# A change to a kernel

A Trainium2 kernel in raw Bass. Each change is traced through the code before it is run; then its result is given, and at the end why.

## The inputs

From the reference program:

~~~python
D_MODEL = 1024
BATCH = 1
SEQ = 512
DEPTH = 1
HEAD_DIM = 64
MIX_WIDTH = D_MODEL
ATTN_WIDTH = MIX_WIDTH // 2
ATTN_Q_HEADS = ATTN_WIDTH // HEAD_DIM
ATTN_KV_HEADS = 2
KV_WIDTH = ATTN_KV_HEADS * HEAD_DIM
WINDOW = 128
ATTN_BLOCK = 128
RWKV_WIDTH = MIX_WIDTH // 4
RWKV_HEADS = RWKV_WIDTH // HEAD_DIM
DECAY_LORA = 64
ICLR_LORA = 64
RWKV_LN_EPS = 64e-5
GLA_VAL_WIDTH = MIX_WIDTH // 4
GLA_HEADS = 4
GLA_VAL_DIM = GLA_VAL_WIDTH // GLA_HEADS
GLA_KEY_WIDTH = GLA_VAL_WIDTH // 2
GLA_KEY_DIM = GLA_KEY_WIDTH // GLA_HEADS
GLA_GATE_LORA = 16
GLA_GATE_NORMALIZER = 16.0
GLA_CHUNK = 64
IN_SPLITS = (ATTN_WIDTH, KV_WIDTH, KV_WIDTH, ATTN_WIDTH,
             3 * RWKV_WIDTH, RWKV_WIDTH,
             GLA_KEY_WIDTH, GLA_KEY_WIDTH, GLA_VAL_WIDTH, GLA_VAL_WIDTH)
IN_WIDTH = 2 * ATTN_WIDTH + 2 * KV_WIDTH + 4 * RWKV_WIDTH + 2 * GLA_KEY_WIDTH + 2 * GLA_VAL_WIDTH
NORM_EPS = 1e-6
DEPTH_2 = 2
N_META = 16
BLOCK_Q = 128
ROPE_THETA = 10000.0
RMS_EPS = 1e-6
def setup_inputs(seed=0):
    out = dict(first_inputs(seed))
    for name, value in second_inputs(seed + 1).items():
        if name != "x":
            out[name + "_2"] = value
    return out
def setup_inputs(seed=0):
    import zlib
    import numpy as np
    out = dict(_drawn_inputs(seed))
    spreads = {}
    factors = {'attn_sinks': 4.357,
     'rwkv_mu_w': 8.0,
     'rwkv_a0': 4.001,
     'rwkv_k_k': 5.165,
     'rwkv_k_a': 2.887,
     'rwkv_ln_w': 3.394,
     'rwkv_ln_b': 4.687,
     'gla_gk_b': 3.448,
     'gla_norm_w': 3.373,
     'da_lambda_q1_2': 8.0,
     'da_subln_2': 3.265,
     'dsa_norm_2': 4.327,
     'dsa_idx_k_norm_2': 5.623,
     'ffn_norm_2': 2.877,
     'ffn_conv_b_2': 2.923}
    for name, (base, spread) in spreads.items():
        noise = np.random.default_rng([zlib.crc32(name.encode()), seed]).standard_normal(out[name].shape)
        drawn = base * np.exp(spread * noise) if base else spread * noise
        out[name] = __import__('jax').numpy.asarray(drawn.astype(out[name].dtype))
    for name, factor in factors.items():
        out[name] = (out[name] * factor).astype(out[name].dtype)
    return out
~~~

## The kernel

This version passes the check below. Parts that the changes do not touch are left out, as marked.

~~~python
import math
from contextlib import ExitStack
import numpy as np
from concourse import mybir
P = 128
D = 1024
KT = D // P
T1 = 512
META = 16
T2 = T1 + META
HALF = T2 // 2
KEEP = META - 4
# ... lines 13 to 18 left out
SPLIT = 2
BIG = 1e30
# ... lines 21 to 33 left out
N_ADA = 16
# ... lines 35 to 41 left out
S_IN1 = N_ADA
# ... lines 43 to 54 left out
def build(nc, ins, out_t):
# ... lines 56 to 62 left out
    def sb(name, shape, dt=F32):
        return ctx.enter_context(nc.sbuf_tensor(name, shape, dt))
    def sem(name):
        return ctx.enter_context(nc.semaphore(name))
# ... lines 67 to 78 left out
    psum = ctx.enter_context(nc.psum_tensor("banks", [P, 8, 512], F32))
# ... lines 80 to 88 left out
    small = sb("small", [P, 64])
# ... lines 90 to 99 left out
    ARENA = 31040
    arena = first.enter_context(nc.sbuf_tensor("arena", [P, ARENA], F32))
# ... lines 102 to 109 left out
        def take(self, *dims):
            n = int(np.prod(dims))
            v = self.base[:, self.at:self.at + n]
            self.at += n
            assert self.at <= self.size, (self.at, self.size)
            names = "abcd"[:len(dims)]
            if len(dims) == 1:
                return v
            return v.rearrange("p (" + " ".join(names) + ") -> p " + " ".join(names), **dict(zip(names[:-1], dims[:-1])))
    def col(name, i=0, n=1):
        a = COL[name][0] + i
        return cols[:, a:a + n]
    c1 = Carve(arena, ARENA)
# ... lines 123 to 127 left out
    mix = c1.take(8, T1)
# ... lines 129 to 134 left out
    sg = c1.take(2, T1)
    asig = c1.take(2, T1)
    front = c1.at
    gq = c1.take(T1)
    gk = c1.take(T1)
    gv = c1.take(2, T1)
    gz = c1.take(T1)
    low = c1.take(T1)
    glow = c1.take(T1)
    att_at = c1.at
    q1 = c1.take(4, T1)
    k1 = c1.take(T1)
    v1 = c1.take(T1)
    p1 = c1.take(2, 2, 256)
    pt1 = c1.take(2, 4 * P)
# ... lines 150 to 155 stand in the diff
    gk1_w = arena[:, c1.at:c1.at + KT * 32].rearrange("p (k m) -> p k m", k=KT)
    lora1 = arena[:, lora1_at:c1.at + KT * 32]
    dmix = c1.take(T1)
    cond = c1.take(D)
    gate_w = c1.take(D)
    h1_tail_at = c1.at
    c1.take(4, T1)
    cg = Carve(arena[:, att_at:ARENA], ARENA - att_at)
    g_b = norm_tmp[:, 0:T1]
    g_d = cg.take(2, T1)
    g_ql = cg.take(2, T1 // 2)
    g_sq = cg.take(2, T1)
    g_cols = cg.take(16)
    g_kl = cg.take(2, T1)
    g_vt = cg.take(4, 256)
# ... lines 171 to 177 stand in the diff
    g_kd = ch.take(T1)
    g_o = ch.take(2, T1)
    cr = Carve(arena[:, front:ARENA], ARENA - front)
# ... lines 181 to 185 left out
    cr.at = max(cr.at, g_end)
# ... lines 187 to 191 left out
    r_zr = r_e_flat[:, 0:4 * T1].rearrange("p (q m t) -> p m q t", q=2, m=16)
    r_z2 = r_e_flat[:, 4 * T1:6 * T1].rearrange("p (m t) -> p m t", m=16)
# ... lines 194 to 200 stand in the diff
    r_mt = r_n[:, 0, :, :]
    r_s = r_n[:, 1, :, :]
# ... lines 203 to 212 left out
    glamask = first.enter_context(nc.sbuf_tensor("glamask", [P, 7, T1 // 2], U8))
    diagmask = first.enter_context(nc.sbuf_tensor("diagmask", [P, P], U8))
    gblock = first.enter_context(nc.sbuf_tensor("gblock", [P, 256], F32))
    reset64 = first.enter_context(nc.sbuf_tensor("reset64", [P, T1], F32))
# ... lines 217 to 219 left out
    class Overlay:
        def __init__(self):
            self.at = 0
        def take(self, name, at, dims):
            if at > self.at:
                rounded.enter_context(nc.sbuf_tensor("ahead_of_" + name, [P, at - self.at], F32))
            self.at = at + int(np.prod(dims))
            return rounded.enter_context(nc.sbuf_tensor(name, [P, *dims], F32R))
    over = Overlay()
    mix_r = over.take("mix_r", mix_at, (KT, T1))
# ... lines 230 to 259 left out
    cb.at = ARENA2 - 8 * 2 * T2 - 5 * 1024
# ... lines 261 to 285 left out
    heads_out.enter_context(nc.sbuf_tensor("ahead_of_o_lo", [P, 2 * T2], F32))
    o_lo = heads_out.enter_context(nc.sbuf_tensor("o_lo", [P, KT, T2], F32R))
    heads_out.enter_context(nc.sbuf_tensor("ahead_of_o_hi", [P, ARENA2 - 8 * 2 * T2 - 10 * T2], F32))
# ... lines 289 to 291 left out
    third.enter_context(nc.sbuf_tensor("tables_again", [P, 2 * T2], F32))
# ... lines 293 to 307 left out
    lo_summed = [sem(f"lo_summed{r}") for r in range(W_RING)]
    names = """once_dve once_pe once_act r_sums r_pointwise r_inputs r_norm_pe r_norm_dve r_norm_act slot_used params_in x_in consts_in meta_in out_stored dve_step act_step
# ... lines 310 to 316 stand in the diff
            rope_in rope_read rope_done v_ch v_tr v_tok a_sc a_max a_exp a_prob a_tr a_pt a_pv a_o
            hd_sq hd_sum hd_var hd_std hd_tr o_last_tr o_last_hi o_last hd_done res_done u_evac conv_done silu_done a_ready
            w_hi_done w_split_d w_negated sq_used x_hi o_hi o_split prod_done a_hi_done final_done y_sum
                    i_sc i_relu i_acc sel_done sel_spread q_last""".split()
    scattered = [sem(f"scattered{i}") for i in range(2)]
    S = {n: sem(n) for n in names}
# ... lines 323 to 334 left out
    ALONE = 17
# ... lines 336 to 366 left out
    def eye64(n):
        return rmask[:, 256:320].rearrange("p (a m) -> p a m", a=1).to_broadcast([P, n, 64])
# ... lines 369 to 378 stand in the diff
        return v.rearrange("p (n a w) -> p n a w", a=2, w=1 << lv)[:, :, late, :]
# ... lines 380 to 421 left out
        hd, n = DA_UNITS[v]
# ... lines 423 to 464 left out
        mm = nc.tensor.matmul
# ... lines 466 to 472 left out
        def both(g, w, x, j, k, first, last, parts=ALL):
# ... lines 474 to 484 left out
        def project(s0, groups, v, free, after=None, parts=ALL, between=None, parts_of=None, pair_of=lambda g: g):
# ... lines 486 to 930 left out
    def act_block2(act, st):
        A = nc.scalar.activation
# ... lines 933 to 935 left out
        def ahead(n):
            weight_high(act, n + W_RING - 1)
# ... lines 938 to 1110 left out
        st.link(A(k_inv, k_inv, ACT.Ln, bias=eps_col))
        A(k_inv, k_inv, ACT.Exp, scale=-0.5).then_inc(S["once_act"], 1)
# ... lines 1113 to 1150 left out
    def weight_low(ve, n):
        ve.wait_ge(S["w_hi_done"], n - S_SPLIT + 1)
        nc.vector.tensor_tensor(ring_lo(n), ring_slot(n), ring_hi(n).bitcast(F32), ALU.subtract).then_inc(S["w_split_d"], 1)
    def vector_block2(ve, st):
        V = nc.vector
# ... lines 1156 to 1254 left out
        def da_attention():
# ... lines 1256 to 1278 left out
            def scale(hd):
# ... lines 1280 to 1285 left out
            def low(j):
# ... lines 1287 to 1317 left out
        def dsa_soft(v):
# ... lines 1319 to 1322 left out
            if p is None:
                V.tensor_tensor_reduce(out=halves(dsa_prob(v, 0)), in0=psum[:, 2 * (v % 2):2 * (v % 2) + 2, 0:HALF], in1=halves(sel[:, 3, :]),
                                       scale=-0.125, scalar=BIG, op0=ALU.add, op1=ALU.min, accum_out=stat[:, v % 4, 0:1]).then_inc(S["a_max"], 2)
# ... lines 1326 to 1433 left out
        st.did(V.scalar_tensor_tensor(out=cosT, in0=cosT, scalar=-0.125, in1=rs[:, :], op0=ALU.mult, op1=ALU.mult))
        st.link(V.scalar_tensor_tensor(out=sinT, in0=sinT, scalar=-0.125, in1=rs[:, :], op0=ALU.mult, op1=ALU.mult))
# ... lines 1436 to 1454 left out
        V.scalar_tensor_tensor(out=k_inv, in0=bank(6), scalar=1.0 / P, in1=k_rs, op0=ALU.mult, op1=ALU.mult).then_inc(S["once_dve"], 1)
# ... lines 1456 to 1498 left out
        taken = 0
# ... lines 1500 to 1531 left out
        last = KT - 1
# ... lines 1533 to 1607 left out
    def _(pe):
        mm = nc.tensor.matmul
# ... lines 1610 to 1643 left out
        def free_bank(n):
            if n == ALONE or n == ALONE + 1:
                pe.wait_ge(S["in1_evac"], n - 4)
            elif n > ALONE:
                pe.wait_ge(S["in1_evac"], n - 1)
            elif n >= 8:
                pe.wait_ge(S["in1_evac"], n - 7)
# ... lines 1651 to 1677 left out
        pe.wait_ge(S["in1_evac"], 2)
        pe.wait_ge(S["c_in"], 32)
        for j in range(5):
            free_bank(8 + j)
            mm(bank((8 + j) % 8), lora2[:, j, :], (low if j < 4 else glow), start=True, stop=True).then_inc(S["lora_done"], 1)
        for g in range(7, 11):
            in1(g + 6, g)
        def v1_transposes():
            pe.wait_ge(S["in1_evac"], ALONE - 1)
            pe.wait_ge(S["tables_in"], 32)
            for t in range(4):
                last = nc.tensor.transpose(psum[:, 7, t * P:(t + 1) * P], v1[:, t * P:(t + 1) * P], ident[:, :])
            last.then_inc(S["v1_trans"], 1)
        v1_transposes()
        units = [(n, g) for n in range(4) for g in range(4)]
        def s1_scores(u):
            n, g = units[u]
            lo = max(0, n - 1) * P
            w = (n + 1) * P - lo
            if u >= 2:
                pe.wait_ge(S["s1_soft"], u - 1)
            else:
                pe.wait_ge(S["in1_evac"], ALONE)
            for s in range(2):
                r = slice(64 * s, 64 * s + 64)
# ... lines 1703 to 1715 left out
        def s1_values(u):
# ... lines 1717 to 1721 left out
            if u >= 1:
                pe.wait_ge(S["s1_out"], u)
# ... lines 1724 to 1728 left out
            last.then_inc(S["s1_pv"], 1)
# ... lines 1730 to 1747 left out
        def spread_columns(out, src):
            for n in range(4):
                for s in range(2):
# ... lines 1751 to 1779 stand in the diff
            if c >= 2:
                pe.wait_ge(S["g_ost"], c - 1)
            t = slice(c * P, (c + 1) * P)
            for j in range(2):
# ... lines 1784 to 1786 left out
                for q in range(2):
# ... lines 1788 to 1800 stand in the diff
        last.then_inc(S["g_tr"], 1)
        pe.wait_ge(S["g_trc"], 3)
# ... lines 1803 to 1822 stand in the diff
        for j in range(2):
            pe.wait_ge(S["g_osq"], j + 1)
            column_sums(psum[:, 6 + j, 0:8], g_o_sq(j)).then_inc(S["g_osum"], 1)
        def both_heads(out, lhs, rhs, start=True, stop=True):
            for s in range(2):
                r = slice(64 * s, 64 * s + 64)
                last = mm(out(s), lhs[r], rhs[r], start=start, stop=stop)
            return last
        def products(m):
            o = 256 * (m % 2)
            both_heads(lambda s: psum[64 * s:64 * s + 64, m // 2, o:o + P], r_z1[:, m, :], r_zr[:, m, :, :])
# ... lines 1834 to 1846 stand in the diff
        for m in range(12, 16):
# ... lines 1848 to 1885 left out
        for lv in range(6):
# ... lines 1887 to 1948 left out
        for i in range(2):
            pe.wait_ge(S["r_ysb"], i + 1)
            mm(r_bank(i, 1), bones, sg[:, i, :], start=True, stop=True).then_inc(S["r_norm_pe"], 1)
# ... lines 1952 to 1974 left out
    def _(pool):
        g = nc.gpsimd
        g.memset(zb[:, :, 0:1], 0.0).then_inc(S["zeroed"], 1)
        def g_distance(lv):
            n = T1 // (2 << lv)
            e, b = g_e(lv), g_b.rearrange("p (n w) -> p n w", w=2 << lv)
            edge = b[:, :, (1 << lv) - 1:1 << lv].to_broadcast([P, n, 1 << lv])
            g.tensor_tensor(g_half(e, lv, 1), b[:, :, 1 << lv:2 << lv], edge, ALU.subtract)
# ... lines 1983 to 1998 stand in the diff
                    pool.wait_ge(S["r_masked"], 4 * i + 4)
# ... lines 2000 to 2003 left out
                g.tensor_tensor(items(r_n[:, lv % 2], i), items(r_pr, i)[:, :, 0, :], lvlmask[:, lv:lv + 1, :].to_broadcast([P, 8, 64]),
# ... lines 2005 to 2007 left out
    def _(act):
        A = nc.scalar.activation
# ... lines 2010 to 2020 left out
        A(rs[:, 0:T1], rs[:, 0:T1], ACT.Exp, scale=-0.5).then_inc(S["norm_std"], 1)
        for q in range(4):
            act.wait_ge(S["slot_used"], 4 * q + 4)
            A(ada_row[:, q, :], psum[:, 2 + q, :], ACT.Copy).then_inc(S["ada_copied"], 1)
        for k in range(KT):
            act.wait_ge(S["hn_ready"], k + 1)
            A(h1_hi(k), h1[:, k, 1:T1 + 1], ACT.Copy).then_inc(S["x_hi"], 1)
        weight_high(act, S_SPLIT)
        weight_high(act, S_SPLIT + 1)
        def take(item):
            if item == 1:
                act.wait_ge(S["slot_used"], S_SPLIT)
            elif item < 8 and item != 0:
                act.wait_ge(S["slot_used"], S_IN1 + item)
            elif item == 0:
                act.wait_ge(S["lora_done"], 1)
            elif item < 13:
                act.wait_ge(S["lora_done"], 2 + item - 8)
            else:
                act.wait_ge(S["slot_used"], S_IN1 + item - 6 + 1)
            return in_bank(item)
        def evac(dst, item, func=ACT.Copy, part=slice(0, P), **kw):
            return A(dst, in_bank(item)[part], func, **kw)
        def ahead(g):
            act.wait_ge(S["slot_used"], S_IN1 + g + 1)
            weight_high(act, S_IN1 + g + SPLIT)
        done = S["in1_evac"]
        take(0)
        evac(low[0:64, :], 0, ACT.Tanh, slice(0, 64))
        evac(low[64:P, :], 0, part=slice(64, P)).then_inc(done, 1)
        take(1)
        evac(glow, 1).then_inc(done, 1)
        for j in range(4):
            ahead(1 + j)
            take(2 + j)
            evac(q1[:, j, :], 2 + j).then_inc(done, 1)
        ahead(5)
        take(6)
        evac(k1, 6).then_inc(done, 1)
        ahead(6)
        take(7)
        evac(v1, 7).then_inc(done, 1)
        for j in range(2):
            take(8 + j)
            evac(sg[:, j, :], 8 + j, ACT.Sigmoid, bias=col("w0", j)).then_inc(done, 1)
        for j in range(2):
            take(10 + j)
# ... lines 2068 to 2073 stand in the diff
            evac(agate[:, j, :], 13 + j, ACT.Silu).then_inc(done, 1)
            if j == 0:
                act.wait_ge(S["g_absz"], 1)
                st.link(A(norm_tmp[:, 0:T1], norm_tmp[:, 0:T1], ACT.Exp))
                A(norm_tmp[:, 0:T1], norm_tmp[:, 0:T1], ACT.Ln, bias=1.0).then_inc(S["g_ln"], 1)
        act.wait_ge(S["v1_trans"], 1)
        A(v1tok, psum[:, 7, 0:512].rearrange("p (a b) -> p a b", a=4), ACT.Copy).then_inc(S["v1_tok"], 1)
        def s1_exp(u):
            n, g = divmod(u, 4)
            w = 256 if n else P
            act.wait_ge(S["s1_soft"], u + 1)
            o = 24 + 8 * (u % 2)
            for s in range(2):
                A(p1[:, u % 2, s, 0:w], p1[:, u % 2, s, 0:w], ACT.Exp, bias=small[:, o + 2 + s:o + 3 + s],
                  accum_out=small[:, o + 4 + s:o + 5 + s])
            A(small[:, o + 6:o + 8], small[:, o + 6:o + 8], ACT.Exp).then_inc(S["s1_exp"], 1)
        def s1_copy(u):
            n, g = divmod(u, 4)
            w = 4 * P if n else 2 * P
            act.wait_ge(S["s1_trans"], u + 1)
            if u >= 2:
                act.wait_ge(S["s1_pv"], u - 1)
            A(pt1[:, u % 2, 0:w], psum[:, 6, 0:w], ACT.Copy).then_inc(S["s1_pt"], 1)
        LATE = ([(zb[:, j, 1:T1 + 1], 1.0) for j in range(6)] + [(gq, 32.0 ** -0.5), (gk, 1.0)] + [(gv[:, j, :], 1.0) for j in range(2)]
# ... lines 2098 to 2106 stand in the diff
        act.wait_ge(S["cond_in"], 16)
        A(cond, cond, ACT.Silu).then_inc(S["c_silu"], 1)
# ... lines 2109 to 2121 stand in the diff
            taken += 1
        act.wait_ge(S["g_cum"], 2)
        A(g_d[:, 1, :], g_d[:, 1, :], ACT.Exp, scale=1.0 / 16).then_inc(S["g_exp"], 1)
        A(g_d[:, 0, :], g_b, ACT.Exp, scale=1.0 / 16).then_inc(S["g_exp"], 1)
        for j in range(2):
            act.wait_ge(S["g_tr"], j + 1)
# ... lines 2128 to 2153 stand in the diff
            A(g_o[:, 0:2, c * P:(c + 1) * P], psum[:, c % 2, 0:2 * P].rearrange("p (j t) -> p j t", j=2), ACT.Copy).then_inc(S["g_ost"], 1)
        act.wait_ge(S["g_ost"], 4)
        for j in range(2):
            A(g_o_sq(j), g_o[:, j, :], ACT.Square).then_inc(S["g_osq"], 1)
        for j in range(2):
            act.wait_ge(S["g_ovar"], j + 1)
            A(g_cols[:, 8 * j:8 * j + 8], g_cols[:, 8 * j:8 * j + 8], ACT.Sqrt).then_inc(S["g_osq"], 1)
        def r_tokens(k):
            act.wait_ge(S["r_tokps"], k + 1)
            m = 2 * TURNS[k]
            A(r_tok[:, m:m + 2, :, :], psum[:, 4 * (k % 2) + 3, :].rearrange("p (u q m) -> p u q m", u=2, q=4), ACT.Copy).then_inc(S["r_toksb"], 1)
        def r_copy(dst, i, b, **kw):
            return A(items(dst, i), r_bank(i, b).rearrange("p (u m) -> p u m", u=8), ACT.Copy, **kw)
        for lv in range(6):
# ... lines 2168 to 2176 left out
        for i in range(2):
            act.wait_ge(S["r_wps"], 2 + 2 * i + 2)
            r_copy(r_wt, i, 1, scale=-1.0).then_inc(S["r_wsb"], 1)
            act.wait_ge(S["r_ups"], i + 1)
            r_copy(r_ub, i, 3).then_inc(S["r_usb"], 1)
        def out_high(k):
            A(mix_hi(k), mix[:, k, :], ACT.Copy).then_inc(S["x_hi"], 1)
        for i in range(2):
            act.wait_ge(S["r_yps"], i + 1)
            A(sg[:, i, :], r_bank(i, 2), ACT.Copy).then_inc(S["r_ysb"], 1)
        act.wait_ge(S["s1_out"], 16)
        out_high(0)
        out_high(1)
        for i in range(2):
            act.wait_ge(S["r_norm_dve"], i + 1)
            A(r_bon[:, i, :], sg[:, i, :], ACT.Square).then_inc(S["r_norm_act"], 1)
# ... lines 2193 to 2197 left out
        act.wait_ge(S["g_done"], 2)
# ... lines 2199 to 2220 left out
    def _(ve):
        V = nc.vector
# ... lines 2223 to 2232 left out
        for q in range(4):
# ... lines 2234 to 2240 left out
            if q:
                ve.wait_ge(S["hn_ready"], k)
                for j in (k - 2, k - 1):
                    V.tensor_tensor(zb_d(j), h1[:, j, 0:T1], h1[:, j, 1:T1 + 1], ALU.subtract).then_inc(S["shift_diff"], 1)
        ve.wait_ge(S["hn_ready"], KT)
        for k in range(KT - 2, KT):
            V.tensor_tensor(zb_d(k), h1[:, k, 0:T1], h1[:, k, 1:T1 + 1], ALU.subtract).then_inc(S["shift_diff"], 1)
        ve.wait_ge(S["lora_in"], 16)
        for k in range(KT):
            V.tensor_scalar(loraW[:, k, 0:64], loraW[:, k, 0:64], col("mu_w", k), None, ALU.mult)
            V.tensor_scalar(loraW[:, k, 64:P], loraW[:, k, 64:P], col("mu_a", k), None, ALU.mult).then_inc(S["lora_scaled"], 1)
# ... lines 2252 to 2254 left out
        for k in range(KT):
            ve.wait_ge(S["x_hi"], k + 1)
            V.tensor_tensor(h1_lo(k), h1[:, k, 1:T1 + 1], h1_hi(k).bitcast(F32), ALU.subtract).then_inc(S["hn_ready"], 1)
        weight_low(ve, S_SPLIT + 1)
        ve.wait_ge(S["zeroed"], 1)
        def token_mix(j):
            ve.wait_ge(S["in1_evac"], ALONE + 1 + j)
# ... lines 2262 to 2264 left out
        def gate_sum(j):
            ve.wait_ge(S["c_silu"], 2)
            ve.wait_ge(S["gate_in"], 16 * (j + 1))
            if j:
                ve.wait_ge(S["gate_used"], j)
            V.tensor_tensor_reduce(out=gate_w, in0=gate_w, in1=cond, scale=1.0, scalar=0.0,
                                   op0=ALU.mult, op1=ALU.add, accum_out=ada[:, N_ADA + j:N_ADA + j + 1]).then_inc(S["gate_used"], 1)
        for g in range(1, 7):
            weight_low(ve, S_IN1 + g + SPLIT)
        ve.wait_ge(S["in1_evac"], 13)
        V.scalar_tensor_tensor(out=norm_tmp[:, 0:T1], in0=gz, scalar=-1.0, in1=gz, op0=ALU.mult, op1=ALU.min).then_inc(S["g_absz"], 1)
        weight_low(ve, S_IN1 + 7 + SPLIT)
        ve.wait_ge(S["g_ln"], 1)
        st.link(V.scalar_tensor_tensor(out=gz, in0=gz, scalar=0.0, in1=norm_tmp[:, 0:T1], op0=ALU.min, op1=ALU.subtract))
        for g in range(8, 11):
            weight_low(ve, S_IN1 + g + SPLIT)
        ve.wait_ge(S["tables_in"], 32)
        def s1_max(u):
            n, g = divmod(u, 4)
            w = 256 if n else P
            o = 24 + 8 * (u % 2)
            ve.wait_ge(S["s1_scores"], u + 1)
            if u >= 2:
                ve.wait_ge(S["s1_trans"], u - 1)
            for s in range(2):
                st.did(V.tensor_tensor_reduce(out=p1[:, u % 2, s, 0:w], in0=psum[:, 2 * (u % 2) + s, 0:w],
                                              in1=alibi[:, g + 4 * s, 256 - w:256], scale=0.125, scalar=-BIG, op0=ALU.add, op1=ALU.max,
                                              accum_out=small[:, o + s:o + s + 1]))
            st.settle()
            sinks = cols[:, COL["sinks"][0] + g:COL["sinks"][0] + g + 5:4]
            st.link(V.tensor_tensor(small[:, o:o + 2], small[:, o:o + 2], sinks, ALU.max))
            V.tensor_tensor(small[:, o + 6:o + 8], sinks, small[:, o:o + 2], ALU.subtract)
            V.tensor_scalar(small[:, o + 2:o + 4], small[:, o:o + 2], -1.0, None, ALU.mult).then_inc(S["s1_soft"], 1)
        def s1_normalise(u):
            n, g = divmod(u, 4)
            w = 256 if n else P
            o = 24 + 8 * (u % 2)
            ve.wait_ge(S["s1_exp"], u + 1)
            st.link(V.tensor_tensor(small[:, o + 4:o + 6], small[:, o + 4:o + 6], small[:, o + 6:o + 8], ALU.add))
            st.link(V.reciprocal(small[:, o + 4:o + 6], small[:, o + 4:o + 6]))
            V.tensor_scalar(p1[:, u % 2, 0, 0:w], p1[:, u % 2, 0, 0:w], small[:, o + 4:o + 5], None, ALU.mult)
            V.tensor_scalar(p1[:, u % 2, 1, 0:w], p1[:, u % 2, 1, 0:w], small[:, o + 5:o + 6], None, ALU.mult).then_inc(S["s1_prob"], 1)
        def s1_gate(u):
            n, g = divmod(u, 4)
            t = slice(n * P, (n + 1) * P)
            ve.wait_ge(S["s1_pv"], u + 1)
            V.tensor_tensor(mix[:, g, t], psum[:, 7, 0:P], agate[:, g, t], ALU.mult).then_inc(S["s1_out"], 1)
        s1_max(0)
# ... lines 2313 to 2319 stand in the diff
                s1_max(u + 1)
            if u >= 1:
# ... lines 2322 to 2324 left out
            elif u >= 8:
                gate_sum(u - 8)
# ... lines 2327 to 2332 stand in the diff
        ve.wait_ge(S["s1_pv"], 16)
        ve.wait_ge(S["g_cum"], 1)
# ... lines 2335 to 2361 stand in the diff
            for c, at in enumerate(G_STATE_AT):
                st.did(V.tensor_tensor(g_s[:, c, :], psum[:, at[0], at[1]:at[1] + 256], gblock[:, :], ALU.mult))
            st.settle()
            st.link(V.scalar_tensor_tensor(out=g_s[:, 1, :], in0=g_s[:, 0, :], scalar=g_d[:, 0, 2 * P - 1:2 * P], in1=g_s[:, 1, :], op0=ALU.mult, op1=ALU.add))
# ... lines 2366 to 2405 stand in the diff
        last.then_inc(S["r_inputs"], 1)
# ... lines 2407 to 2409 left out
        ve.wait_ge(S["r_pointwise"], 6)
# ... lines 2411 to 2414 left out
        V.tensor_tensor(r_e[:, E_DOWN], zk, r_e[:, E_DOWN], ALU.mult).then_inc(S["r_inputs"], 1)
        ve.wait_ge(S["r_sums"], 3)
        V.tensor_tensor(mix[:, 4:6, :], psum[:, 4:6, :], zv, ALU.mult).then_inc(S["r_inputs"], 1)
# ... lines 2418 to 2422 left out
        def first_level(i):
            ve.wait_ge(S["r_masked"], 4 * i + 4)
            V.tensor_tensor(items(r_n[:, 0], i), items(r_pr, i)[:, :, 0, :], lvlmask[:, 0:1, :].to_broadcast([P, 8, 64]), ALU.mult).then_inc(S["r_n0"], 1)
        for j in range(2):
            ve.wait_ge(S["g_osum"], j + 1)
            V.tensor_scalar(g_cols[:, 8 * j:8 * j + 8], psum[:, 6 + j, 0:8], 1.0 / 64, 1e-5, ALU.mult, ALU.add).then_inc(S["g_ovar"], 1)
        masked(0)
        masked(1)
        for j in range(2):
            ve.wait_ge(S["g_osq"], 2 + j + 1)
            V.reciprocal(g_cols[:, 8 * j:8 * j + 8], g_cols[:, 8 * j:8 * j + 8]).then_inc(S["g_ovar"], 1)
        masked(2)
        masked(3)
        for j in range(2):
            ve.wait_ge(S["g_osum"], 2 + j + 1)
            st.link(V.scalar_tensor_tensor(out=g_kl[:, j, :], in0=bank(6 + j), scalar=col("gla_norm"), in1=g_o[:, j, :], op0=ALU.mult, op1=ALU.mult))
            V.tensor_tensor(mix[:, 6 + j, :], g_kl[:, j, :], ggate[:, j, :], ALU.mult).then_inc(S["g_done"], 1)
        first_level(0)
# ... lines 2441 to 2446 stand in the diff
            ve.wait_ge(S["r_tps"], i + 1)
            V.tensor_tensor(items(r_x, i)[:, :, 0, :], r_bank(i, 0).rearrange("p (u m) -> p u m", u=8), eye64(8), ALU.add).then_inc(S["x_upd"], 1)
        for lv in range(1, 5):
# ... lines 2450 to 2468 left out
        for i in range(2):
            ve.wait_ge(S["r_kps"], i + 1)
            V.tensor_tensor(r_s[:, 8 * i + 1:8 * i + 8], r_whole(i, 2, 7),
                            r_el[:, 8 * i:8 * i + 7].rearrange("p (u o) -> p u o", o=1).to_broadcast([P, 7, 64]), ALU.mult).then_inc(S["r_ssb"], 1)
# ... lines 2473 to 2481 left out
        def out_low(j):
            k = MIX_ORDER[j]
            ve.wait_ge(S["x_hi"], KT + j + 1)
            V.tensor_tensor(mix_lo(k), mix[:, k, :], mix_hi(k).bitcast(F32), ALU.subtract).then_inc(S["hn_ready"], 1)
        for i in range(2):
            ve.wait_ge(S["r_norm_pe"], i + 1)
            V.scalar_tensor_tensor(out=sg[:, i, :], in0=r_bank(i, 1), scalar=-1.0 / 64, in1=sg[:, i, :], op0=ALU.mult, op1=ALU.add).then_inc(S["r_norm_dve"], 1)
# ... lines 2489 to 2500 left out
        for i in range(2):
# ... lines 2502 to 2504 left out
            V.tensor_tensor(mix[:, 4 + i, :], r_kk[:, i, :], rgate[:, i, :], ALU.mult).then_inc(S["r_done"], 1)
# ... lines 2506 to 2545 left out
def _layout(a):
# ... lines 2547 to 2550 left out
    aq, ak, av, ag, rkv, rg, gq, gk, gv, gg = np.split(w_in, cut[:-1], axis=1)
# ... lines 2552 to 2665 left out
~~~

## The check

Each version is built for the chip and then run in the instruction-level simulator with its race detector on. The run must end, and the outputs must be finite and agree with the reference within bounds. A version can fail by a data race, a semaphore race, a deadlock, NaN or inf, wrong values, a read of memory that it has not written, or a refusal by the build. The simulator fills memory that was never written with NaN and refuses most reads of bytes that still belong to an earlier tile. The race detector takes semaphore waits and drains, with what follows from them, as order. Queue order serves between TensorE's matmuls and transposes, except in the row-tile case below; on another engine it does not order a compute instruction's write after an earlier compute instruction's read, whatever the distance. It also counts as data races, when nothing orders them, two engines on one PSUM bank and 32-partition quadrant, reads included; two matmuls from different row tiles of one tiling mode into one bank and quadrant; and two Pool instructions in which different Q7 cores both read or both write the same 16 partitions, the cores being counted from each operand's start partition. A wait on an engine's compute instruction covers its earlier compute instructions. Most reads of SBUF or PSUM bytes last written under another tensor's name are refused, padding included.

## Change 1, to the kernel above

~~~diff
--- before.py
+++ after.py
@@ -150,6 +150,7 @@
     v1tok = c1.take(4, P)
     tail_at = c1.at
     alibi = c1.take(8, 256)
+    lora2_at = c1.at
     lora2 = c1.take(5, P)
     lora1_at = c1.at
     loraW = c1.take(KT, P)
@@ -171,7 +172,7 @@
     g_kt = cg.take(4, P)
     g_s = cg.take(3, 256)
     g_qe = cg.take(T1)
-    g_es = cg.take(2, T1)
+    g_es = arena[:, lora2_at:lora2_at + 4 * T1].rearrange("p (a t) -> p a t", a=4)
     g_end = att_at - front + cg.at
     ch = Carve(hn_raw, KT * (T2 + 1))
     g_at = ch.take(4, T1)
@@ -194,7 +195,7 @@
     r_z1 = r_kk.rearrange("p i t -> p (i t)").rearrange("p (m t) -> p m t", m=16)
     E_DEC, E_UP, E_DOWN = 0, 1, 2
     agate_flat = agate.rearrange("p k t -> p (k t)")
-    r_b = agate_flat[:, 0:2 * T1].rearrange("p (i t) -> p i t", i=2)
+    r_b = mix[:, 6:8, :]
     r_bon = agate_flat[:, 2 * T1:4 * T1].rearrange("p (i t) -> p i t", i=2)
     r_dec = sg
     r_sq = mix[:, 4:6, :]
@@ -310,7 +311,7 @@
         c_in c_silu x_in_2 cond_in ada_copied ada_cols lora_in gate_in gate_used norm_sq norm_sum  norm_std hn_ready shift_diff lora_scaled
         lora_done in1_evac zeroed zero_cols
         s1_scores s1_soft s1_exp s1_prob s1_trans s1_pt s1_pv s1_out v1_trans v1_tok
-        g_absz g_ln g_cum g_diff tables_in g_exp g_lvl g_score g_taken g_zero g_tr g_trc g_qk g_sc g_sd g_ops g_ost g_osq g_osum g_ovar g_done
+        g_absz g_ln g_cum g_diff tables_in g_exp g_lvl g_score g_taken g_copied g_zero g_tr g_trc g_qk g_sc g_sd g_ops g_ost g_osq g_osum g_ovar g_done
                    r_prod r_masked r_tokps r_toksb
         r_n0 r_nready r_tps r_tsb r_xps x_upd r_wps r_wsb r_wtsb r_mps r_ups r_usb r_kps r_sps r_ssb r_dps r_dsb r_yps r_ysb
                 r_done x1_done
@@ -369,10 +370,12 @@
     def r_last(i, c):
         return 2 + 2 * (c - 1) + i + 1
     def g_e(lv):
-        return (low, glow, gz, g_es[:, 0, :], g_es[:, 1, :], low, glow)[lv]
+        return (low, glow, gz)[lv] if lv < 3 else g_es[:, lv - 3, :]
     def y1(g):
         return y1_buf[:, g, :]
     G_STATE_AT = ((7, 0), (7, 256), (4, 0))
+    def g_scored(lv):
+        return 4 * (lv + 2)
     def g_o_sq(j):
         return g_sq[:, j, :]
     def g_half(v, lv, late):
@@ -1751,29 +1754,38 @@
                     last = mm(out[64 * s:64 * s + 64, n * P:(n + 1) * P], src[:, 2 * n + s:2 * n + s + 1].to_broadcast([P, 64]), ident[:, :],
                               start=True, stop=True)
             return last
+        def g_diagonal():
+            pe.wait_ge(S["in1_evac"], ALONE + 8)
+            pe.wait_ge(S["s1_soft"], 16)
+            for c in range(4):
+                t = slice(c * P, (c + 1) * P)
+                for hd in range(4):
+                    r = slice(32 * hd, 32 * hd + 32)
+                    last = mm(psum[:, hd, t], gk[r, t], gq[r, t], start=True, stop=True)
+                    if c == 3:
+                        last.then_inc(S["g_score"], 1)
         def g_scores(lv):
-            if lv < 7:
-                pe.wait_ge(S["g_lvl"], lv + 1)
-            if lv == 1:
+            pe.wait_ge(S["g_lvl"], lv + 1)
+            if lv == 0:
+                pe.wait_ge(S["g_taken"], 2)
+            elif lv == 1:
                 pe.wait_ge(S["g_trc"], 3)
                 pe.wait_ge(S["g_sc"], 1)
-            elif lv:
-                pe.wait_ge(S["g_taken"], 2 * (lv - 1))
+            elif lv < 6:
+                pe.wait_ge(S["g_taken"], 2 * lv)
+            else:
+                pe.wait_ge(S["g_copied"], 1)
             if lv == 2:
-                pe.wait_ge(S["r_pointwise"], 1)
+                pe.wait_ge(S["r_pointwise"], 2)
                 for i in range(2):
                     last = column_sums(psum[:, 2, 256 + 8 * i:264 + 8 * i], r_sq[:, i, :])
                 last.then_inc(S["r_sums"], 1)
             for c in range(4):
                 t = slice(c * P, (c + 1) * P)
+                o = slice(c * 64, (c + 1) * 64)
                 for hd in range(4):
                     r = slice(32 * hd, 32 * hd + 32)
-                    b = 4 * (lv % 2) + hd
-                    if lv < 7:
-                        o = slice(c * 64, (c + 1) * 64)
-                        last = mm(psum[:, b, o], g_kl[r, lv % 2, t], g_ql[r, lv % 2, o], start=True, stop=True)
-                    else:
-                        last = mm(psum[:, b, t], gk[r, t], gq[r, t], start=True, stop=True)
+                    last = mm(psum[:, 4 * (lv % 2) + hd, o], g_kl[r, lv % 2, t] if lv else gk[r, t], g_ql[r, lv % 2, o], start=True, stop=True)
                     if c == 3:
                         last.then_inc(S["g_score"], 1)
         def g_outputs(c):
@@ -1788,13 +1800,13 @@
                     e = j * P + 64 * q
                     last = mm(o[64 * q:64 * q + 64], g_vt[:, c, e:e + 64], g_at[:, 2 * j + q, t], start=c == 0, stop=True)
             last.then_inc(S["g_ops"], 1)
+        g_diagonal()
         pe.wait_ge(S["in1_evac"], ITEMS)
-        pe.wait_ge(S["s1_out"], 16)
         for j in range(2):
             for c in range(4):
                 last = nc.tensor.transpose(psum[:, 4 + j, c * P:(c + 1) * P], gv[:, j, c * P:(c + 1) * P], ident[:, :])
             last.then_inc(S["g_tr"], 1)
-        g_scores(0)
+        pe.wait_ge(S["s1_out"], 16)
         pe.wait_ge(S["g_qk"], 1)
         for c in range(3):
             last = nc.tensor.transpose(psum[:, 6, c * P:(c + 1) * P], g_kd[:, c * P:(c + 1) * P], ident[:, :])
@@ -1803,20 +1815,20 @@
         for c, at in enumerate(G_STATE_AT):
             last = mm(psum[:, at[0], at[1]:at[1] + 256], g_kt[:, c, :], g_vt[:, c, :], start=True, stop=True)
         last.then_inc(S["g_sd"], 1)
-        for lv in range(1, 8):
+        for lv in range(7):
             g_scores(lv)
-        pe.wait_ge(S["g_taken"], 14)
-        pe.wait_ge(S["r_inputs"], 4)
+        pe.wait_ge(S["g_copied"], 3)
+        pe.wait_ge(S["r_inputs"], 5)
         for i in range(2):
             last = spread_columns(bank(2 + i), r_cols[:, 8 * i:8 * i + 8])
         last.then_inc(S["r_sums"], 1)
-        pe.wait_ge(S["g_taken"], 16)
+        pe.wait_ge(S["g_taken"], 10)
         pe.wait_ge(S["g_qk"], 2)
         g_outputs(0)
         g_outputs(1)
         g_outputs(2)
         g_outputs(3)
-        pe.wait_ge(S["r_inputs"], 5)
+        pe.wait_ge(S["r_inputs"], 6)
         for i in range(2):
             last = mm(bank(4 + i), bones, r_bon[:, i, :], start=True, stop=True)
         last.then_inc(S["r_sums"], 1)
@@ -1834,13 +1846,13 @@
             last = both_heads(lambda s: psum[64 * s:64 * s + 64, m // 2, o + P:o + 2 * P], r_z2[:, m, :], r_zr[:, m, :, :])
             if m % 2:
                 last.then_inc(S["r_prod"], 1)
-        pe.wait_ge(S["r_inputs"], 6)
+        pe.wait_ge(S["r_inputs"], 7)
         for m in range(8):
             products(m)
         for j in range(2):
             pe.wait_ge(S["g_ovar"], 2 + j + 1)
             spread_columns(bank(6 + j), g_cols[:, 8 * j:8 * j + 8]).then_inc(S["g_osum"], 1)
-        pe.wait_ge(S["r_inputs"], 7)
+        pe.wait_ge(S["r_inputs"], 8)
         for m in range(8, 12):
             products(m)
         pe.wait_ge(S["g_done"], 2)
@@ -1983,16 +1995,12 @@
             g.tensor_tensor(g_half(e, lv, 0), edge, b[:, :, 0:1 << lv], ALU.subtract).then_inc(S["g_diff"], 1)
         pool.wait_ge(S["g_cum"], 1)
         pool.wait_ge(S["lora_done"], 6)
-        for lv in range(3):
+        for lv in range(7):
+            if lv == 6:
+                pool.wait_ge(S["gate_used"], 1)
             g_distance(lv)
         pool.wait_ge(S["slot_used"], S_IN1 + N_IN1)
         g.memset(g_at, 0.0).then_inc(S["g_zero"], 1)
-        pool.wait_ge(S["s1_out"], 16)
-        pool.wait_ge(S["s1_pv"], 16)
-        for lv in range(3, 7):
-            if lv >= 5:
-                pool.wait_ge(S["g_lvl"], lv - 4)
-            g_distance(lv)
         for lv in range(1, 6):
             for i in range(2):
                 if lv == 1:
@@ -2068,6 +2076,8 @@
             evac(asig[:, j, :], 10 + j, ACT.Sigmoid, bias=col("a0", j)).then_inc(done, 1)
         take(12)
         evac(gz, 12, ACT.Identity, bias=col("gk_b")).then_inc(done, 1)
+        act.wait_ge(done, 11)
+        A(r_dec, sg, ACT.Copy, scale=-math.exp(-0.5)).then_inc(S["r_pointwise"], 1)
         for j in range(4):
             ahead(7 + j)
             take(13 + j)
@@ -2098,9 +2108,9 @@
                 + [(rgate[:, j, :], 1.0) for j in range(2)] + [(ggate[:, j, :], 1.0) for j in range(2)])
         def late(j):
             dst, f = LATE[j]
-            ahead(11 + j)
             take(ALONE + j)
             evac(dst, ALONE + j, scale=f).then_inc(done, 1)
+            ahead(11 + j)
         def g_power(lv):
             act.wait_ge(S["g_diff"], lv + 1)
             A(g_e(lv), g_e(lv), ACT.Exp, scale=1.0 / 16).then_inc(S["g_exp"], 1)
@@ -2109,13 +2119,13 @@
         taken = 0
         s1_exp(0)
         for u in range(16):
-            while 8 * taken + 7 <= 7 * u + 6 and taken < 14:
+            while 8 * taken + 7 <= 7 * u + 6 and taken < 13:
                 late(taken)
                 taken += 1
             s1_copy(u)
             if u + 1 < 16:
                 s1_exp(u + 1)
-            if 8 <= u < 11:
+            if 8 <= u < 15:
                 g_power(u - 8)
         while taken < 14:
             late(taken)
@@ -2128,26 +2138,37 @@
             A(g_vt[:, :, j * P:(j + 1) * P], psum[:, 4 + j, 0:512].rearrange("p (c m) -> p c m", c=4), ACT.Copy).then_inc(S["g_trc"], 1)
         act.wait_ge(S["g_tr"], 3)
         A(g_kt[:, 0:3, :], psum[:, 6, 0:384].rearrange("p (c m) -> p c m", c=3), ACT.Copy).then_inc(S["g_trc"], 1)
-        for lv in range(3, 7):
-            g_power(lv)
         zk = zb[:, 2:4, 1:T1 + 1]
         for i in range(2):
             A(r_kk[:, i, :], zk[:, i, :], ACT.Copy, scale=col("k_k", i))
         for i in range(2):
             last = A(r_sq[:, i, :], zk[:, i, :], ACT.Square, scale=col("k_k", i))
         last.then_inc(S["r_pointwise"], 1)
-        A(r_dec, sg, ACT.Copy, scale=-math.exp(-0.5)).then_inc(S["r_pointwise"], 1)
         act.wait_ge(S["r_inputs"], 1)
         A(r_e[:, E_DOWN], r_b, ACT.Exp, scale=-1.0)
         A(r_e[:, E_UP], r_b, ACT.Exp).then_inc(S["r_pointwise"], 1)
+        act.wait_ge(S["r_inputs"], 3)
         for i in range(2):
             last = A(r_bon[:, i, :], asig[:, i, :], ACT.Identity, scale=col("k_a", i), bias=small[:, 40 + i:41 + i])
         last.then_inc(S["r_pointwise"], 1)
         A(rgate, rgate, ACT.Silu)
         A(ggate, ggate, ACT.Silu)
-        act.wait_ge(S["r_inputs"], 2)
+        act.wait_ge(S["r_inputs"], 4)
         A(r_cols[:, 0:16], r_cols[:, 0:16], ACT.Sqrt).then_inc(S["r_pointwise"], 1)
-        act.wait_ge(S["r_inputs"], 3)
+        def g_copy(lv):
+            w = 1 << lv
+            act.wait_ge(S["g_score"], g_scored(lv))
+            act.wait_ge(S["g_taken"], 10)
+            for i in range(64 // w):
+                keys_at = slice(2 * i * w, 2 * i * w + w)
+                at = g_at[keys_at].rearrange("p h (c a w) -> p h c a w", c=4, w=w)[:, :, :, 2 * i + 1, :]
+                score = psum[keys_at, 4 * (lv % 2):4 * (lv % 2) + 4, 0:T1 // 2].rearrange("p h (c i w) -> p h c i w", c=4, w=w)[:, :, :, i, :]
+                last = A(at, score, ACT.Copy)
+            last.then_inc(S["g_copied"], 1)
+        g_copy(4)
+        g_copy(5)
+        g_copy(6)
+        act.wait_ge(S["g_lvl"], 7)
         A(r_e[:, E_DEC], r_dec, ACT.Exp).then_inc(S["r_pointwise"], 1)
         for c in range(4):
             act.wait_ge(S["g_ops"], c + 1)
@@ -2313,7 +2334,7 @@
         split = 0
         for u in range(16):
             s1_normalise(u)
-            while 8 * split + 7 <= 7 * u + 6 and split < 14:
+            while 8 * split + 7 <= 7 * u + 6 and split < 13:
                 weight_low(ve, S_IN1 + 11 + split + SPLIT)
                 split += 1
             if u + 1 < 16:
@@ -2327,6 +2348,15 @@
             if u == 3:
                 ve.wait_ge(S["consts_in"], 16 * 9)
                 V.tensor_tensor_scan(g_b, reset128[:, :], gz, 0.0, ALU.mult, ALU.add).then_inc(S["g_cum"], 1)
+            if u == 0:
+                ve.wait_ge(S["consts_in"], 16 * 9)
+                ve.wait_ge(S["r_pointwise"], 1)
+                for i in range(2):
+                    last = V.tensor_tensor_scan(r_b[:, i, :], reset64[:, :], r_dec[:, i, :], 0.0, ALU.mult, ALU.add)
+                last.then_inc(S["r_inputs"], 1)
+            elif u == 1:
+                ve.wait_ge(S["r_inputs"], 1)
+                V.tensor_tensor(r_dec, r_b, r_dec, ALU.subtract).then_inc(S["r_inputs"], 1)
         s1_gate(15)
         ve.wait_ge(S["in1_evac"], ITEMS)
         ve.wait_ge(S["s1_out"], 16)
@@ -2335,27 +2365,30 @@
         b128 = g_b.rearrange("p (n w) -> p n w", w=P)
         V.tensor_tensor(g_d[:, 1, :].rearrange("p (n w) -> p n w", w=P), b128[:, :, P - 1:P].to_broadcast([P, 4, P]), b128, ALU.subtract).then_inc(S["g_cum"], 1)
         def g_level(lv):
-            ve.wait_ge(S["g_exp"], lv + 1 if lv < 3 else lv + 3)
-            V.tensor_tensor(g_ql[:, lv % 2, :].rearrange("p (n w) -> p n w", w=1 << lv), g_half(gq, lv, 1), g_half(g_e(lv), lv, 1), ALU.mult)
-            V.tensor_tensor(g_kl[:, lv % 2, :], gk, g_e(lv), ALU.mult).then_inc(S["g_lvl"], 1)
+            ve.wait_ge(S["g_exp"], lv + 1)
+            if lv >= 2:
+                ve.wait_ge(S["g_score"], g_scored(lv - 2))
+            last = V.tensor_tensor(g_ql[:, lv % 2, :].rearrange("p (n w) -> p n w", w=1 << lv), g_half(gq, lv, 1), g_half(g_e(lv), lv, 1), ALU.mult)
+            if lv:
+                last = V.tensor_tensor(g_half(g_kl[:, lv % 2, :], lv, 0), g_half(gk, lv, 0), g_half(g_e(lv), lv, 0), ALU.mult)
+            last.then_inc(S["g_lvl"], 1)
+        def g_take_diagonal():
+            ve.wait_ge(S["g_zero"], 1)
+            for hd in range(0, 4, 2):
+                ve.wait_ge(S["g_score"], hd + 2)
+                for h in (hd, hd + 1):
+                    last = V.copy_predicated(g_at[:, h, :].rearrange("p (c m) -> p c m", c=4), diagmask[:, :].rearrange("p (a m) -> p a m", a=1).to_broadcast([P, 4, P]),
+                                             psum[:, h, :].rearrange("p (c m) -> p c m", c=4))
+                last.then_inc(S["g_taken"], 1)
         def g_take(lv):
-            if lv == 0:
-                ve.wait_ge(S["g_zero"], 1)
             for hd in range(0, 4, 2):
-                ve.wait_ge(S["g_score"], 4 * lv + hd + 2)
+                ve.wait_ge(S["g_score"], 4 * (lv + 1) + hd + 2)
                 b = 4 * (lv % 2) + hd
-                if lv:
-                    ve.wait_ge(S["g_taken"], 2 * (lv - 1) + hd // 2 + 1)
-                if lv < 7:
-                    at = g_at[:, hd:hd + 2, :].rearrange("p h (n a w) -> p h n a w", a=2, w=1 << lv)[:, :, :, 1, :]
-                    shape = [P, 2, T1 // 2]
-                    V.copy_predicated(at, glamask[:, lv:lv + 1, :].to_broadcast(shape).rearrange("p h (n w) -> p h n w", w=1 << lv),
-                                      psum[:, b:b + 2, 0:T1 // 2].rearrange("p h (n w) -> p h n w", w=1 << lv)).then_inc(S["g_taken"], 1)
-                else:
-                    for h in (hd, hd + 1):
-                        last = V.copy_predicated(g_at[:, h, :].rearrange("p (c m) -> p c m", c=4), diagmask[:, :].rearrange("p (a m) -> p a m", a=1).to_broadcast([P, 4, P]),
-                                                 psum[:, b + h - hd, :].rearrange("p (c m) -> p c m", c=4))
-                    last.then_inc(S["g_taken"], 1)
+                ve.wait_ge(S["g_taken"], 2 * lv + hd // 2 + 1)
+                at = g_at[:, hd:hd + 2, :].rearrange("p h (n a w) -> p h n a w", a=2, w=1 << lv)[:, :, :, 1, :]
+                shape = [P, 2, T1 // 2]
+                V.copy_predicated(at, glamask[:, lv:lv + 1, :].to_broadcast(shape).rearrange("p h (n w) -> p h n w", w=1 << lv),
+                                  psum[:, b:b + 2, 0:T1 // 2].rearrange("p h (n w) -> p h n w", w=1 << lv)).then_inc(S["g_taken"], 1)
         zr, zk, zv = (zb[:, 2 * q:2 * q + 2, 1:T1 + 1] for q in range(3))
         def g_state():
             ve.wait_ge(S["g_sd"], 1)
@@ -2366,40 +2399,31 @@
             V.scalar_tensor_tensor(out=g_s[:, 2, :], in0=g_s[:, 1, :], scalar=g_d[:, 0, 3 * P - 1:3 * P], in1=g_s[:, 2, :],
                                    op0=ALU.mult, op1=ALU.add).then_inc(S["g_sc"], 1)
         g_level(0)
-        ve.wait_ge(S["g_exp"], 4)
+        ve.wait_ge(S["g_exp"], 8)
         V.tensor_tensor(g_kd, gk, g_d[:, 1, :], ALU.mult).then_inc(S["g_qk"], 1)
+        g_take_diagonal()
         g_level(1)
-        ve.wait_ge(S["g_exp"], 5)
+        ve.wait_ge(S["g_exp"], 9)
         V.tensor_tensor(g_qe, gq, g_d[:, 0, :], ALU.mult).then_inc(S["g_qk"], 1)
-        V.tensor_scalar(small[:, 40:42], col("k_a", 0, 2), -1.0, 1.0, ALU.mult, ALU.add)
+        V.tensor_scalar(small[:, 40:42], col("k_a", 0, 2), -1.0, 1.0, ALU.mult, ALU.add).then_inc(S["r_inputs"], 1)
+        g_state()
         g_take(0)
-        g_state()
         g_level(2)
-        ve.wait_ge(S["r_pointwise"], 2)
-        for i in range(2):
-            last = V.tensor_tensor_scan(r_b[:, i, :], reset64[:, :], r_dec[:, i, :], 0.0, ALU.mult, ALU.add)
-        last.then_inc(S["r_inputs"], 1)
         g_take(1)
         g_level(3)
         ve.wait_ge(S["r_sums"], 1)
-        ve.wait_ge(S["g_score"], 4 * 2 + 4)
+        ve.wait_ge(S["g_score"], g_scored(2))
         V.tensor_copy(r_cols[:, 0:16], psum[:, 2, 256:272]).then_inc(S["r_inputs"], 1)
         g_take(2)
         g_level(4)
-        ve.wait_ge(S["r_inputs"], 1)
-        V.tensor_tensor(r_dec, r_b, r_dec, ALU.subtract).then_inc(S["r_inputs"], 1)
         g_take(3)
         g_level(5)
-        g_take(4)
         g_level(6)
-        g_take(5)
         ve.wait_ge(S["r_pointwise"], 5)
         st.link(V.tensor_scalar(r_cols[:, 0:16], r_cols[:, 0:16], 1e-12, None, ALU.max))
         V.reciprocal(r_cols[:, 0:16], r_cols[:, 0:16]).then_inc(S["r_inputs"], 1)
-        g_take(6)
         st.did(V.tensor_tensor(zk, zk, r_bon, ALU.mult))
         st.did(V.tensor_copy(r_el.rearrange("p (i c o) -> p i c o", i=2, o=1), r_e[:, E_UP].rearrange("p i (c t) -> p i c t", c=8)[:, :, :, 63:64]))
-        g_take(7)
         st.settle()
         for i in range(2):
             last = V.scalar_tensor_tensor(out=r_bon[:, i, :], in0=zr[:, i, :], scalar=col("r_k", i), in1=zk[:, i, :], op0=ALU.mult, op1=ALU.mult)
@@ -2441,6 +2465,7 @@
         for b in range(4, 8):
             masked(b)
         first_level(1)
+        weight_low(ve, S_IN1 + 24 + SPLIT)
         for i in range(2):
             ve.wait_ge(S["r_n0"], i + 1)
             V.tensor_tensor(items(r_x, i)[:, :, 1, :], items(r_n[:, 0], i), eye64(8), ALU.add)
~~~

### Trace

1. Hunks in order.
- `g_es` leaves `cg` for four rows at `lora2_at`; `cg` and `g_end` shrink by 1024 floats.
- `r_b` goes from `agate` to `mix[:, 6:8]`.
- New semaphore `g_copied`; `g_e` uses four `g_es` rows; `g_scored(lv) = 4*(lv+2)`.
- PE: `g_diagonal` runs first (banks 0-3), then levels 0-6; waits renumbered; `s1_out` wait moved.
- Pool: seven distances in one loop; only level 6 waits `gate_used` 1.
- ACT: `r_dec` early, `late` reordered, seven `g_power` inside the loop, `g_copy(4..6)` PSUM to `g_at`.
- DVE: scan and subtract at u=0 and u=1, half-written `g_kl`, separate diagonal take, `weight_low` of the last weight deferred.

2. Does `g_es` land on live bytes? Relative to `lora2_at`: `lora2` 0-640, `loraW` 640-1664, `gk1_w` 1664-1920 under `dmix` 1664-2176, `cond` from 2176. The rows cover 0-2048. `lora2`, `loraW` and `gk1_w` are read by PE up to the lora products; Pool has `pool.wait_ge(S["lora_done"], 6)`, which is 1+5. Only row 3 (1536-2048, level 6) meets `dmix`. `gate_sum(0)` comes at u=8, in an `elif u >= 8` behind the branch that is left out; the `token_mix` items (late 0-5, taken at u=1 to 6) fit before it. `gate_used` 1 then covers those earlier DVE instructions.

3. Does `g_end` moving expose `g_es` to the RWKV tensors? From `front`, `att_at` is 3584; the attention part is 2048+512+512+1024+1024+512+2048 = 7680, so `g_es` is 11264-13312. `cg.at` is 6416, so `g_end` is 10000. The `cr` takes are left out, so the places of `r_kk` and `r_e` cannot be read. ACT writes `r_kk`, E_DOWN and E_UP before DVE has read every level; only E_DEC carries `act.wait_ge(S["g_lvl"], 7)`. Were `r_e` at 12288, E_DEC would end exactly at 13312 and the others would be clear, but that is not shown. This place stays open.

4. `r_b` in `mix[:, 6:8]`: the scan waits `r_pointwise` 1, an ACT instruction after `take(0)`, hence after the first lora product. Attention writes only `mix[:, g]` with g below 4, and `r_sq` is `mix[:, 4:6]`. ACT reads `r_b` for `r_pointwise` 3; `mix[:, 6 + j]` is overwritten after DVE's wait for 6. Ordered both ways.

5. `r_dec` is in place on `sg`: `act.wait_ge(done, 11)` counts low, glow, q 3-6, k1 7, v1 8, sg 9-10, asig 11, so `sg` is finished. The subtract at u=1 waits `r_inputs` 1. E_DEC needs 2, and ACT has waited for 4.

6. Counts. `r_pointwise`: r_dec 1, r_sq 2, E_UP 3, r_bon 4, Sqrt 5, E_DEC 6; PE's column sums now wait 2. `r_inputs`: scan 1, subtract 2, small 3, copy 4, reciprocal 5, bonus 6, E_DOWN 7, value product 8; PE waits 5, 6, 7, 8. ACT's `r_bon` waits 3, which covers the `small[:, 40:42]` bias and the last `s1_gate` read of `agate`. Each of the two has a single incrementing engine in the printed lines.

7. `g_diagonal`: `gk` is late item 7, count ALONE+8, as waited. Banks 0-3 were last read by `s1_max`; `s1_soft` 16 closes that. Each bank `hd` gets one row tile, the same one `g_scores(0)` puts there. The gv transposes into banks 4, 5 follow ITEMS; banks 6 and 7 follow `s1_out` 16.

8. Levels by hand. Score counts: diagonal 4, level 0 8, level 3 20, level 4 24, level 6 32. Taken: diagonal 2, level 0 4, level 1 6, level 2 8, level 3 10.
- Level 0 waits taken 2; level 1 waits `g_trc` 3 and `g_sc` 1 for banks 4-7.
- Level 2 waits 4, level 4 waits 8, level 5 waits 10, level 6 waits `g_copied` 1 for banks 0-3.
- `g_level(6)` waits 24, so slot 0 of `g_ql` and `g_kl` is free of level 4's reads.
Each bank reuse follows its reader.

9. Does the half-written `g_kl` feed NaN? Slot 1 first gets only its early half, while PE reads all of `g_kl[r, lv % 2, t]`. `g_kl` lies at 2576-3600 from `att_at`, over `v1` and `p1`, both wholly written under `arena`. The late halves hold finite numbers and become output partitions of late keys. `glamask` must select early keys, since a late key in the pair precedes no query of another block; `g_copy` reads only partitions `2*i*w` to `2*i*w + w`. Level 0 with plain `gk` is right, because the early key is its own edge and its factor is exp(0).

10. `g_copy`: level 4 has w=16, starts 0, 32, 64, 96; level 5 starts 0, 64; level 6 start 0. Query block `2*i+1` of each 128 meets score block `i` of each 64, which is how `g_ql` packs the late halves. The Trainium skill on PSUM lets ScalarE read it and forbids two engines in one bank and quadrant: copying level 4 (banks 0-3) runs beside level 5 (banks 4-7), and DVE's takes have ended at `g_taken` 10. PE overwrites banks 2-3 and reads `g_at` only after `g_copied` 3.

11. Bank 2 columns 256-272: DVE's copy waits `r_sums` 1 and score 16, so level 2's matmuls have ended; level 4 needs taken 8, made after that copy.

12. Cycles? ACT at u=14 waits `g_diff` 7, Pool waits DVE's u=8, which needs only earlier ACT work. `g_state` needs `g_sd`, which PE issues before `g_scores(0)` after `g_qk` 1 and `g_trc` 3. Sqrt (5) precedes `g_copy`, and DVE reaches `g_level(6)` without waiting on `g_copied`. DVE's scan waits consts 9 at u=0 rather than u=3; the DMA queue is left out.

13. `late`: `take(17+j)` and `ahead(11+j)` wait the same value S_IN1+12+j, so the swap is harmless. The 14th runs after the loop. PE's free wait for item 30 is 29, within the 13 done. The deferred `weight_low` is for S_IN1+26, past the 25 input groups, so the output projection uses it, after RWKV.

14. `g_exp`: seven powers, then 8 and 9, as DVE waits.

15. Forecast: no printed line shows a fault. The riskiest access is `g_es` in the lora space, closed by `lora_done` 6, `gate_used` 1 and, for E_DEC, `g_lvl` 7. The remaining risk is a data race with `r_kk` or E_UP at the unseen offsets. A pass is expected.

Verdict before the run: it passes the check (chance of passing: 66 in 100).

### Result

The version failed with a data race.

~~~text
RaceCondition: Single-core race (core 0)
WRITE(arena) without proper synchronization with prior op READ(mix_r) which is PE instruction #366, but this WRITE is only synchronized with PE instructions through #356.
Prior Instruction I-726 :  PE Matmult out=[dt.float32@banks_set+2560:[[4096, 128], [1, 512]]] in=[dt.float32r@mix_r_set+3072:[[4096, 128], [1, 512]], dt.float32r@ring_r_set+256:[[4096, 128], [1, 128]]] start_tensor_calc=False stop_tensor_calc=False tile_size=(128, 128) tile_position=(0, 0) 
Current Instruction I-16697 : DVE TensorScalarPtr wait:S[r_pointwise]>=1 out=[dt.float32@arena_set+7296:[[31040, 128], [1, 512]]] in=[dt.float32@reset64_set:[[512, 128], [1, 512]], 0, dt.float32@arena_set+11408:[[31040, 128], [1, 512]]] op0=AluOpType.mult reverse0=False op1=AluOpType.add reverse1=False apply_transpose=False is_tensor_scalar_addr=False is_scalar_tensor_tensor=True is_tensor_tensor_scan=True negate_second_output=False 
~~~

## Trying a fix

The write at arena+7296 is DVE's scan into `r_b[:, 0]`. The late PE read is #366 on `mix_r` at +3072 = 6·512, row 6. Both tensors start at `mix_at`, so this is `mix[:, 6]`; PE is covered only to #356. Evidently the overlay rows still feed input-projection matmuls, likely as split `h1`. At `u == 0`, `r_pointwise` 1 follows ACT's item 12, whose `take` needs only S_IN1+7, while late items up to 30 remain. The change's new place plus early scan caused it. The write must follow the last group. `in1_evac` ITEMS supplies that through ACT's S_IN1+25 wait. Going back to `agate` alone would meet the `s1_gate` reads. Scan and subtract therefore go after the existing ITEMS and `s1_out` waits, keeping counts 1 and 2. `r_sq` already starts after ITEMS.

~~~diff
--- before.py
+++ after.py
@@ -2349,16 +2349,13 @@
                 ve.wait_ge(S["consts_in"], 16 * 9)
                 V.tensor_tensor_scan(g_b, reset128[:, :], gz, 0.0, ALU.mult, ALU.add).then_inc(S["g_cum"], 1)
-            if u == 0:
-                ve.wait_ge(S["consts_in"], 16 * 9)
-                ve.wait_ge(S["r_pointwise"], 1)
-                for i in range(2):
-                    last = V.tensor_tensor_scan(r_b[:, i, :], reset64[:, :], r_dec[:, i, :], 0.0, ALU.mult, ALU.add)
-                last.then_inc(S["r_inputs"], 1)
-            elif u == 1:
-                ve.wait_ge(S["r_inputs"], 1)
-                V.tensor_tensor(r_dec, r_b, r_dec, ALU.subtract).then_inc(S["r_inputs"], 1)
         s1_gate(15)
         ve.wait_ge(S["in1_evac"], ITEMS)
         ve.wait_ge(S["s1_out"], 16)
+        ve.wait_ge(S["r_pointwise"], 1)
+        for i in range(2):
+            last = V.tensor_tensor_scan(r_b[:, i, :], reset64[:, :], r_dec[:, i, :], 0.0, ALU.mult, ALU.add)
+        last.then_inc(S["r_inputs"], 1)
+        ve.wait_ge(S["r_inputs"], 1)
+        V.tensor_tensor(r_dec, r_b, r_dec, ALU.subtract).then_inc(S["r_inputs"], 1)
         ve.wait_ge(S["s1_pv"], 16)
         ve.wait_ge(S["g_cum"], 1)
~~~

All input-projection reads of `mix_r` now precede the scan, and the consts wait at `u == 3` already covers `reset64`. `r_inputs` keeps scan 1, subtract 2, small 3, so no later wait changes, and ACT needs count 1 only after its loop, so no cycle arises. The remaining risk is a fault the first one hid: `r_kk`, E_UP or E_DOWN over the `g_es` rows at unseen offsets. That weighs moderately against a pass. Chance of passing: 70 in 100.

The patched version passed the check.

The pass confirms that waiting for the input projections removes the race, and the run raised no fault at the `g_es` offsets; it was not run on a chip. The patch cures the fault at its place. It gives up the scan and subtract inside the attention loop, while the early `r_dec` copy and `r_b` in `mix[:, 6:8]` stay. That the racing reads take split `h1` was a guess at left-out lines. The try also misread one wait: `take(12)` waits `lora_done` 6, while S_IN1+7 is what `take(7)` waits; neither covers the late projections.

## Why change 1 failed

The deciding rule is the check's: a write must be ordered after another engine's earlier read of the same bytes by a wait that covers that read, whatever name the read uses. Before the change two things protected these lines: `r_b` lay in `agate`, and its scan came after `ve.wait_ge(S["in1_evac"], ITEMS)`. A chip would be exposed too: the Trainium skill's architecture page calls unsynchronised concurrent access to the same memory a real hazard, and an early scan would replace a matmul operand (not run).

The trace in hindsight. Step 4 went wrong. It followed accesses under the name `mix` only, noted that "Attention writes only `mix[:, g]` with g below 4" and closed with "Ordered both ways." It assumed that nothing else used rows 6 and 7, and took `r_pointwise` 1, after the first lora product, as enough.

The printed `mix_r = over.take("mix_r", mix_at, (KT, T1))` gives those bytes a second, F32R name. `out_low` subtracts `mix_hi(k)` from `mix[:, k, :]`, so both must be live at once and `mix_r` is hardly the home of `mix_hi`; an earlier matmul operand was the question to ask. Step 13 worked through the late projections but never set them against the scan moved to u=0.

The riskiest access named in step 15, `g_es`, was not the fault: the patched version leaves it where the change put it, and passes. The place that step 3 left open raised no fault in that run either. The eight `r_inputs` counts of step 6 hold, and the patched version keeps them.

To carry over. When a buffer moves into another's space and its write moves earlier, list every name laid over those bytes, overlays included, and find a wait that covers each engine's last read of them before the new write.
